# A change to a kernel

A Trainium2 kernel in Tile. Each change is traced through the code before it is run; then its result is given, and at the end why.

## The inputs

From the reference program:

~~~python
D_MODEL = 1024
BATCH = 1
SEQ = 256
DEPTH = 1
MEM_LEN = 256
POOL_WIDTH = D_MODEL // 2
POOL_WINDOWS = (2, 4, 8, 16)
POOL_GROUP = POOL_WIDTH // len(POOL_WINDOWS)
ATTN_WIDTH = D_MODEL - POOL_WIDTH
ATTN_HEAD_DIM = 64
ATTN_HEADS = ATTN_WIDTH // ATTN_HEAD_DIM
IN_WIDTH = POOL_WIDTH + 3 * ATTN_WIDTH
MOBA_BLOCK = 256
MOBA_TOPK = 3
Q_CHUNK = 16
XATTN_HEADS = 4
XATTN_HEAD_DIM = D_MODEL // XATTN_HEADS
D_FF = -(-8 * D_MODEL // (3 * 256)) * 256
DEEPNORM_ALPHA = (2.0 * DEPTH) ** 0.25
DEEPNORM_BETA = (8.0 * DEPTH) ** -0.25
LN_EPS = 1e-5
kernel_name = "hymba_pool_moba_deepnorm_layer"
_drawn_inputs = setup_inputs
def setup_inputs(seed: int = 0) -> dict:
    key = jax.random.key(seed)
    ks = jax.random.split(key, 20)
    f32 = jnp.float32
    nrm = lambda k, shape, s: jax.random.normal(k, shape, f32) * s
    L, D = DEPTH, D_MODEL
    return {
        "x": nrm(ks[0], (BATCH, SEQ, D), 1.0),
        "mem": nrm(ks[1], (BATCH, MEM_LEN, D), 1.0),
        "w_in": nrm(ks[2], (L, D, IN_WIDTH), D ** -0.5),
        "w_pool": nrm(ks[3], (L, len(POOL_WINDOWS), POOL_GROUP, POOL_GROUP), POOL_GROUP ** -0.5),
        "pool_scale": 1.0 + nrm(ks[4], (L, POOL_WIDTH), 0.02),
        "w_out": nrm(ks[5], (L, D, D), D ** -0.5 * DEEPNORM_BETA),
        "ln1_g": 1.0 + nrm(ks[6], (L, D), 0.02),
        "ln1_b": nrm(ks[7], (L, D), 0.02),
        "w_xq": nrm(ks[8], (L, D, D), D ** -0.5),
        "w_xkv": nrm(ks[9], (L, D, 2 * D), D ** -0.5),
        "w_xo": nrm(ks[10], (L, D, D), D ** -0.5 * DEEPNORM_BETA),
        "ln2_g": 1.0 + nrm(ks[11], (L, D), 0.02),
        "ln2_b": nrm(ks[12], (L, D), 0.02),
        "w_gate": nrm(ks[13], (L, D, D_FF), D ** -0.5),
        "w_up": nrm(ks[14], (L, D, D_FF), D ** -0.5),
        "w_down": nrm(ks[15], (L, D_FF, D), D_FF ** -0.5 * DEEPNORM_BETA),
        "ln3_g": 1.0 + nrm(ks[16], (L, D), 0.02),
        "ln3_b": nrm(ks[17], (L, D), 0.02),
    }
def setup_inputs(seed=0):
    import zlib
    import numpy as np
    out = dict(_drawn_inputs(seed))
    spreads = {}
    factors = {'pool_scale': 8.0,
     'ln1_b': 2.761,
     'ln2_g': 2.728,
     'ln2_b': 2.769,
     'ln3_g': 2.861,
     'ln3_b': 2.874}
    for name, (base, spread) in spreads.items():
        noise = np.random.default_rng([zlib.crc32(name.encode()), seed]).standard_normal(out[name].shape)
        drawn = base * np.exp(spread * noise) if base else spread * noise
        out[name] = __import__('jax').numpy.asarray(drawn.astype(out[name].dtype))
    for name, factor in factors.items():
        out[name] = (out[name] * factor).astype(out[name].dtype)
    return out
~~~

## The kernel

This version passes the check below. Lines that stand in the diff are not repeated here, as marked.

~~~python
from contextlib import ExitStack
import concourse.bass as bass
import concourse.tile as tile
from concourse import mybir
from concourse.masks import make_identity
from concourse._compat import with_exitstack
F32 = mybir.dt.float32
F32R = mybir.dt.float32r
AF = mybir.ActivationFunctionType
OP = mybir.AluOpType
AX = mybir.AxisListType
P = 128
D = 1024
S = 256
# ... lines 15 to 21 stand in the diff
FB = DFF // P
NFC = DFF // CW
WINDOWS = (2, 4, 8, 16)
PADW = 16
# ... lines 26 to 35 stand in the diff
    ln1_g, ln1_b, w_xq, w_xkv, w_xo, ln2_g, ln2_b, w_gate, w_up, w_down, ln3_g, ln3_b, out,
):
    nc = tc.nc
    cp = ctx.enter_context(tc.tile_pool(name="const", bufs=1))
    wp = ctx.enter_context(tc.tile_pool(name="weights", bufs=W_BUFS))
    ap = ctx.enter_context(tc.tile_pool(name="acts", bufs=A8_BUFS))
# ... lines 42 to 56 stand in the diff
    nc.gpsimd.memset(tri, 0.0)
    nc.gpsimd.affine_select(
        out=tri[:, P:], in_=tri[:, P:], compare_op=OP.is_ge, fill=NEG, base=0,
        pattern=[[-1, P]], channel_multiplier=1,
    )
# ... lines 62 to 154 stand in the diff
        pss = [bank(f"ps{j}").rearrange("p (h s) -> p h s", h=2) for j in range(2)]
        for h in range(2):
            for j in range(2):
                hs = slice(j * HD, (j + 1) * HD)
# ... lines 159 to 173 stand in the diff
            q0, q1 = probs[hp // 2, 0, j][:, hp % 2], probs[hp // 2, 1, j][:, hp % 2]
            nc.tensor.transpose(p0[:, j, :P], q0[:, :P], ident)
            nc.tensor.transpose(p0[:, j, P:], q1[:, :P], ident)
            nc.tensor.transpose(p1[:, j, :], q1[:, P:], ident)
        s0 = sp.tile([P, 2, S], F32, name="s0", bufs=2)
# ... lines 179 to 212 stand in the diff
            nxt = sp.tile([P, PADW + S], F32, name="win", bufs=4)
            nc.vector.tensor_add(nxt[:, 2 * n - 1:], cur[:, 2 * n - 1:], cur[:, n - 1:PADW + S - n])
            cur, n = nxt, 2 * n
        nc.vector.tensor_mul(cur[:, PADW:2 * PADW], cur[:, PADW:2 * PADW], fac[:, g, :])
# ... lines 217 to 305 stand in the diff
            for kk in range(2):
# ... lines 307 to 402 stand in the diff
    import numpy as np
    import concourse.bacc as bacc
    from concourse.bass_utils import run_bass_kernel_spmd
    nc = bacc.Bacc("TRN2", target_bir_lowering=False, num_devices=1)
    arrays, args = {}, []
    for name in _INS:
        a = np.ascontiguousarray(inputs[name])
        a = a.reshape(a.shape[1:])
        arrays[f"in_{name}"] = a
        args.append(nc.dram_tensor(f"in_{name}", a.shape, mybir.dt.from_np(a.dtype), kind="ExternalInput").ap())
    args.append(nc.dram_tensor("out_0", (S, D), F32, kind="ExternalOutput").ap())
    with tile.TileContext(nc) as tc:
        decoder_layer(tc, *args)
    r = run_bass_kernel_spmd(nc, [arrays], core_ids=[0])
    return r.results[0]["out_0"].reshape(1, S, D)
~~~

## The check

Each version is built for the chip and then run in the instruction-level simulator with its race detector on. The run must end, and the outputs must be finite and agree with the reference within bounds. A version can fail by a data race, a semaphore race, a deadlock, NaN or inf, wrong values, a read of memory that it has not written, or a refusal by the build. The simulator fills memory that was never written with NaN and refuses most reads of bytes that still belong to an earlier tile. Tile gives a tile its slot at its first write; tiles of one tag take their slots in the order in which the code first writes them, while other ready work may be reordered; a deadlock over slots is found when the kernel is built.

## Change 1, to the kernel above

~~~diff
--- before.py
+++ after.py
@@ -15,7 +15,6 @@
 T = S // P
 KD = D // P
 CW = 256
-HEADS = 8
 HD = 64
 XH = 4
 DFF = 2816
@@ -26,10 +25,47 @@
 ALPHA = 2.0 ** 0.25
 EPS = 1e-5
 NEG = -3.0e38
-RAW_BUFS, W_BUFS = 5, 8
+RAW_BUFS, W_BUFS, AHEAD = 5, 8, 6
 A8_BUFS = 9
-LAST_T = 3
 PR_BUFS = 6
+def r32(t):
+    return t.bitcast(F32)
+class Stream:
+    def __init__(self, nc, pool):
+        self.nc, self.pool = nc, pool
+        self.src, self.tiles, self.notes = [], [], {}
+        self.used = 0
+    def add(self, src, parts=2):
+        n = src.shape[1] // parts
+        first = len(self.src)
+        self.src += [src[:, i * n:(i + 1) * n, :] for i in range(parts)]
+        return range(first, len(self.src))
+    def before(self, number, load):
+        self.notes.setdefault(number, []).append(load)
+    def prepare(self, upto):
+        nc = self.nc
+        while len(self.tiles) < min(upto, len(self.src)):
+            i = len(self.tiles)
+            for load in self.notes.pop(i, []):
+                load()
+            src = self.src[i]
+            raw = self.pool.tile(list(src.shape), F32, tag="raw", name=f"w{i}r", bufs=RAW_BUFS)
+            nc.sync.dma_start(raw, src)
+            hi = self.pool.tile(list(src.shape), F32R, tag="hi", name=f"w{i}h")
+            lo = self.pool.tile(list(src.shape), F32R, tag="lo", name=f"w{i}l")
+            nc.scalar.copy(hi, raw)
+            nc.vector.tensor_sub(lo, raw, r32(hi))
+            self.tiles.append((hi, lo))
+    def get(self, numbers, k):
+        n = self.src[numbers[0]].shape[1]
+        self.prepare(numbers[k // n] + 1)
+        hi, lo = self.tiles[numbers[k // n]]
+        return hi[:, k % n, :], lo[:, k % n, :]
+    def done(self, numbers, k):
+        n = self.src[numbers[0]].shape[1]
+        if k % n == n - 1:
+            self.used += 1
+            self.prepare(self.used + AHEAD)
 @with_exitstack
 def decoder_layer(
     ctx: ExitStack, tc: tile.TileContext, x, mem, w_in, w_pool, pool_scale, w_out,
@@ -42,15 +78,60 @@
     sp = ctx.enter_context(tc.tile_pool(name="small", bufs=3))
     pa = ctx.enter_context(tc.tile_pool(name="pacc", bufs=4, space=bass.MemoryType.PSUM))
     pb = ctx.enter_context(tc.tile_pool(name="pmisc", bufs=4, space=bass.MemoryType.PSUM))
+    ctx.enter_context(tc.manual_schedule())
     def a8(name, dt=F32):
         return ap.tile([P, KD, S], dt, tag="a8", name=name)
     def bank(name):
         return pb.tile([P, 512], F32, tag="b", name=name)
-    def r32(t):
-        return t.bitcast(F32)
+    def accbank(name):
+        return pa.tile([P, 512], F32, tag="acc", name=name)
+    ws = Stream(nc, wp)
+    def cols(w, c0, parts=2):
+        return ws.add(w[:, c0:c0 + CW].rearrange("(k p) n -> p k n", p=P), parts)
+    def rows(w, k0, c0):
+        return ws.add(w[k0 * P:(k0 + 2) * P, c0:c0 + D].rearrange("(k p) n -> p k n", p=P))
+    c_q = [cols(w_in, 512, 4), cols(w_in, 768)]
+    c_k = [cols(w_in, 1024 + c * CW) for c in range(2)]
+    c_v = [cols(w_in, 1536 + c * CW) for c in range(2)]
+    c_u = [cols(w_in, c * CW) for c in range(2)]
+    c_xk = [cols(w_xkv, c * CW) for c in range(4)]
+    c_mix = [rows(w_out, k, 0) for k in range(0, KD, 2)]
+    c_xv = [rows(w_xkv, k, D) for k in range(0, KD, 2)]
+    c_xq = [cols(w_xq, c * CW) for c in range(4)]
+    c_xo = [rows(w_xo, k, 0) for k in range(0, KD, 2)]
+    c_gu = [(cols(w_gate, c * CW), cols(w_up, c * CW)) for c in range(NFC)]
+    c_dn = [rows(w_down, k, 0) for k in range(0, FB, 2)]
     xt = ap.tile([P, T, D], F32, tag="a8", name="xt")
-    for t in range(T):
-        nc.sync.dma_start(xt[:, t, :], x[t * P:(t + 1) * P, :])
+    mt = ap.tile([P, T, D], F32, tag="a8", name="mt")
+    def load_x(c):
+        nc.sync.dma_start(xt[:, :, c * CW:(c + 1) * CW],
+                          x[:, c * CW:(c + 1) * CW].rearrange("(t p) d -> p t d", p=P))
+    def load_mem():
+        nc.sync.dma_start(mt, mem.rearrange("(t p) d -> p t d", p=P))
+    wpl = cp.tile([P, 4, P], F32, name="wpl")
+    psc = cp.tile([P, 4], F32, name="psc")
+    def load_pool():
+        nc.sync.dma_start(wpl, w_pool.rearrange("g c d -> c g d"))
+        with nc.allow_non_contiguous_dma(reason="512 scales"):
+            nc.sync.dma_start(psc, pool_scale.rearrange("(g d) -> d g", g=4))
+    gb = {}
+    def load_gb(i, g, b):
+        def load():
+            gb[i] = []
+            for v, tag in ((g, "g"), (b, "b")):
+                t = cp.tile([P, D], F32, tag=tag, name=f"{tag}{i}")
+                nc.sync.dma_start(t, v[None, :].to_broadcast([P, D]))
+                gb[i].append(t)
+        return load
+    load_x(0)
+    ws.before(c_q[0][1], lambda: load_x(1))
+    ws.before(c_q[0][2], lambda: load_x(2))
+    ws.before(c_q[0][3], lambda: load_x(3))
+    ws.before(c_v[1][0], load_mem)
+    ws.before(c_u[1][0], load_pool)
+    ws.before(c_mix[0][0], load_gb(1, ln1_g, ln1_b))
+    ws.before(c_xo[0][0], load_gb(2, ln2_g, ln2_b))
+    ws.before(c_dn[2][0], load_gb(3, ln3_g, ln3_b))
     ident = cp.tile([P, P], F32, name="ident")
     make_identity(nc, ident)
     tri = cp.tile([P, S], F32, name="tri")
@@ -62,93 +143,105 @@
     cnt = cp.tile([P, PADW], F32, name="cnt")
     nc.gpsimd.iota(cnt, pattern=[[1, PADW]], base=1, channel_multiplier=0,
                    allow_small_or_imprecise_dtypes=True)
-    fac = cp.tile([P, 4, PADW], F32, name="fac")
-    for g, w in enumerate(WINDOWS):
-        nc.vector.tensor_scalar(fac[:, g, :], cnt, float(w), 1.0 / w, op0=OP.min, op1=OP.mult)
-    nc.vector.reciprocal(fac, fac)
     mhalf = cp.tile([P, 1], F32, name="mhalf")
     nc.gpsimd.memset(mhalf, -0.5)
     upad = cp.tile([P, 4, PADW + S], F32, name="upad")
     nc.gpsimd.memset(upad[:, :, :PADW], 0.0)
-    def split(src, shape, name):
-        n = shape[1] // 2
-        his, los = [], []
-        for i in range(2):
-            sh = [shape[0], n, shape[2]]
-            raw = wp.tile(sh, F32, tag="raw", name=name + "_r", bufs=RAW_BUFS)
-            nc.sync.dma_start(raw, src[:, i * n:(i + 1) * n, :])
-            hi = wp.tile(sh, F32R, tag="hi", name=name + "_h")
-            lo = wp.tile(sh, F32R, tag="lo", name=name + "_l")
-            nc.scalar.copy(hi, raw)
-            nc.vector.tensor_sub(lo, raw, r32(hi))
-            his.append(hi)
-            los.append(lo)
-        return his, los
-    def at(parts, k):
-        n = parts[0].shape[1]
-        return parts[k // n][:, k % n, :]
-    def cols(w, c0, name):
-        return split(w[:, c0:c0 + CW].rearrange("(k p) n -> p k n", p=P), [P, KD, CW], name)
-    def rows(w, k0, c0, name):
-        return split(w[k0 * P:(k0 + 2) * P, c0:c0 + D].rearrange("(k p) n -> p k n", p=P),
-                     [P, 2, D], name)
-    def three(ps, wa, wb, xa, xb, start, stop):
-        nc.tensor.matmul(ps, wa, xa, start=start, stop=False)
-        nc.tensor.matmul(ps, wa, xb, start=False, stop=False)
-        nc.tensor.matmul(ps, wb, xa, start=False, stop=stop)
-    def proj_t(ps, w, f, xT):
-        (wh, wl), (xh, xl) = w, xT
-        s = slice(f * P, (f + 1) * P)
+    fac = cp.tile([P, 4, PADW], F32, name="fac")
+    def three(ps, w, y, start, stop):
+        (wa, wb), (ya, yb) = w, y
+        nc.tensor.matmul(ps, wa, ya, start=start, stop=False)
+        nc.tensor.matmul(ps, wa, yb, start=False, stop=False)
+        nc.tensor.matmul(ps, wb, ya, start=False, stop=stop)
+    def pair(hl, *ix):
+        return hl[0][ix], hl[1][ix]
+    ALL = slice(None)
+    def proj_t(pss, numbers, yT, last=True):
+        for f in range(2):
+            for k in range(KD):
+                hi, lo = ws.get(numbers, k)
+                s = slice(f * P, (f + 1) * P)
+                three(pss[f], (hi[:, s], lo[:, s]), pair(yT, ALL, k), k == 0, k == KD - 1)
+                if f == 1 and last:
+                    ws.done(numbers, k)
+                yield
+    def proj_n(ps, numbers, yT, t, last=True):
         for k in range(KD):
-            three(ps, at(wh, k)[:, s], at(wl, k)[:, s], xh[:, k, :], xl[:, k, :], k == 0, k == KD - 1)
-    def proj_n(accs, chunks, xT, ts, first, last):
-        xh, xl = xT
+            three(ps, pair(yT, ALL, k, slice(t * P, (t + 1) * P)), ws.get(numbers, k), k == 0, k == KD - 1)
+            if last:
+                ws.done(numbers, k)
+            yield
+    def proj_rows(acc, chunks, get, ts, ns, first, last, free):
         nk = 2 * len(chunks)
-        for c, (k0, (wh, wl)) in enumerate(chunks):
+        for c, (k0, numbers) in enumerate(chunks):
             for t in ts:
-                tsl = slice(t * P, (t + 1) * P)
                 for j in range(2):
-                    for n in range(2):
-                        ns = slice(n * 512, (n + 1) * 512)
-                        k = k0 + j
-                        i = 2 * c + j
-                        three(accs[t][n], xh[:, k, tsl], xl[:, k, tsl], at(wh, j)[:, ns], at(wl, j)[:, ns],
-                              first and i == 0, last and i == nk - 1)
-    def transposed(dst, tok, t, name):
-        h, l = dst
+                    i = 2 * c + j
+                    y = pair(get(k0 + j), ALL, slice(t * P, (t + 1) * P))
+                    hi, lo = ws.get(numbers, j)
+                    for n in ns:
+                        s = slice(n * 512, (n + 1) * 512)
+                        three(acc[t][n], y, (hi[:, s], lo[:, s]), first and i == 0, last and i == nk - 1)
+                    if free and t == ts[-1]:
+                        ws.done(numbers, j)
+                    yield
+    def run(gen, n=None):
+        while n is None or n > 0:
+            if next(gen, gen) is gen:
+                return False
+            n = None if n is None else n - 1
+        return True
+    def split(h, l, ps, scale=None):
+        nc.scalar.copy(h, ps)
+        nc.vector.tensor_sub(l, ps, r32(h))
+    def transpose_tok(dst, tok, t, k0):
+        ps = bank("tp")
+        for k in range(4):
+            nc.tensor.transpose(ps[:, k * P:(k + 1) * P], tok[:, (k0 + k) * P:(k0 + k + 1) * P], ident)
         ts = slice(t * P, (t + 1) * P)
-        for k0 in range(0, KD, 4):
-            ps = bank(name)
-            for k in range(4):
-                nc.tensor.transpose(ps[:, k * P:(k + 1) * P], tok[:, (k0 + k) * P:(k0 + k + 1) * P], ident)
-            v = ps.rearrange("p (k t) -> p k t", k=4)
-            nc.scalar.copy(h[:, k0:k0 + 4, ts], v)
-            nc.vector.tensor_sub(l[:, k0:k0 + 4, ts], v, r32(h[:, k0:k0 + 4, ts]))
+        split(dst[0][:, k0:k0 + 4, ts], dst[1][:, k0:k0 + 4, ts], ps.rearrange("p (k t) -> p k t", k=4))
     xT = (a8("xTh", F32R), a8("xTl", F32R))
-    for t in range(T):
-        transposed(xT, xt[:, t, :], t, "xtp")
     qkT = a8("qkT")
     qT, kT = qkT[:, 0:4, :], qkT[:, 4:8, :]
-    vt = cp.tile([P, T, 512], F32, name="vt")
-    for dst, c0, sc in ((qT, 512, HD ** -0.5), (kT, 1024, 1.0)):
-        for c in range(2):
-            w = cols(w_in, c0 + c * CW, "wqk")
-            ps = bank("pqk").rearrange("p (f t) -> p f t", f=2)
+    pss = [accbank(f"pq{f}")[:, :S] for f in range(2)]
+    for c in range(4):
+        ws.prepare(c + 1)
+        ps = bank("tx").rearrange("p (k t) -> p k t", k=2)
+        for k in range(2):
+            for t in range(T):
+                nc.tensor.transpose(ps[:, k, t * P:(t + 1) * P],
+                                    xt[:, t, (2 * c + k) * P:(2 * c + k + 1) * P], ident)
+        split(xT[0][:, 2 * c:2 * c + 2, :], xT[1][:, 2 * c:2 * c + 2, :], ps)
+        for k in range(2 * c, 2 * c + 2):
+            hi, lo = ws.get(c_q[0], k)
             for f in range(2):
-                proj_t(ps[:, f, :], w, f, xT)
-            nc.scalar.mul(dst[:, 2 * c:2 * c + 2, :], ps, sc)
-    def softmax(pt, nh, name):
-        mx = sp.tile([P, 4], F32, name="mx")
-        nc.vector.tensor_reduce(mx[:, :nh], pt, op=OP.max, axis=AX.X, negate=True)
-        return mx
-    def exps(dst, src, mx, nh):
-        sm = sp.tile([P, 4], F32, name="sm")
-        for j in range(nh):
+                s = slice(f * P, (f + 1) * P)
+                three(pss[f], (hi[:, s], lo[:, s]), pair(xT, ALL, k), k == 0, k == KD - 1)
+            ws.done(c_q[0], k)
+    for f in range(2):
+        nc.scalar.mul(qT[:, f, :], pss[f], HD ** -0.5)
+    for dst, numbers, sc in ((qT[:, 2:4, :], c_q[1], HD ** -0.5), (kT[:, 0:2, :], c_k[0], 1.0),
+                             (kT[:, 2:4, :], c_k[1], 1.0)):
+        ps = accbank("pqk").rearrange("p (f t) -> p f t", f=2)
+        run(proj_t([ps[:, f, :] for f in range(2)], numbers, xT))
+        nc.scalar.mul(dst, ps, sc)
+    for g, w in enumerate(WINDOWS):
+        nc.vector.tensor_scalar(fac[:, g, :], cnt, float(w), 1.0 / w, op0=OP.min, op1=OP.mult)
+    nc.vector.reciprocal(fac, fac)
+    def exps(dst, src, mx):
+        sm = sp.tile([P, 2], F32, name="sm", bufs=6)
+        for j in range(2):
             nc.scalar.activation(dst[:, j, :], src[:, j, :], AF.Exp, bias=mx[:, j:j + 1], scale=1.0,
                                  accum_out=sm[:, j:j + 1])
-        nc.vector.reciprocal(sm[:, :nh], sm[:, :nh])
-        for j in range(nh):
+        return sm
+    def scaled(dst, sm):
+        nc.vector.reciprocal(sm, sm)
+        for j in range(2):
             nc.vector.tensor_scalar(dst[:, j, :], dst[:, j, :], sm[:, j:j + 1], None, op0=OP.mult)
+    def negmax(src):
+        mx = sp.tile([P, 2], F32, name="mx", bufs=6)
+        nc.vector.tensor_reduce(mx, src, op=OP.max, axis=AX.X, negate=True)
+        return mx
     probs = {}
     def scores(hq, t):
         w = (t + 1) * P
@@ -159,15 +252,18 @@
                 hp = 2 * hq + h
                 nc.tensor.matmul(pss[j][:, h, :w], qT[hs, hp, t * P:(t + 1) * P], kT[hs, hp, :w],
                                  start=True, stop=True)
+        todo = []
         for j in range(2):
-            pr = sp.tile([P, 2, S], F32, name="pr", bufs=PR_BUFS)
-            nc.vector.tensor_add(pr[:, :, :w], pss[j][:, :, :w],
-                                 tri[:, None, S - w:].to_broadcast([P, 2, w]))
-            mx = softmax(pr[:, :, :w], 2, "a")
-            exps(pr[:, :, :w], pr[:, :, :w], mx, 2)
+            pr = sp.tile([P, 2, S], F32, name="pr", bufs=PR_BUFS)[:, :, :w]
+            nc.vector.tensor_add(pr, pss[j][:, :, :w], tri[:, None, S - w:].to_broadcast([P, 2, w]))
+            mx = negmax(pr)
+            todo.append((pr, exps(pr, pr, mx)))
             probs[hq, t, j] = pr
+        for pr, sm in todo:
+            scaled(pr, sm)
     cT = (a8("cTh", F32R), a8("cTl", F32R))
-    def attend(hp):
+    pts = {}
+    def probs_t(hp):
         p0 = bank("pt0").rearrange("p (j t) -> p j t", j=2)
         p1 = bank("pt1")[:, :S].rearrange("p (j t) -> p j t", j=2)
         for j in range(2):
@@ -179,34 +275,19 @@
         s1 = sp.tile([P, 2, P], F32, name="s1", bufs=2)
         nc.vector.tensor_copy(s0, p0)
         nc.scalar.copy(s1, p1)
+        pts[hp] = s0, s1
+    vt = cp.tile([P, T, 512], F32, name="vt")
+    def attend(hp):
+        s0, s1 = pts[hp]
         po = bank("po")
         for j in range(2):
             hs = slice(j * HD, (j + 1) * HD)
             vs = slice((2 * hp + j) * HD, (2 * hp + j + 1) * HD)
             nc.tensor.matmul(po[hs, :S], vt[:, 0, vs], s0[:, j, :], start=True, stop=False)
             nc.tensor.matmul(po[hs, P:S], vt[:, 1, vs], s1[:, j, :], start=False, stop=True)
-        nc.scalar.copy(cT[0][:, 4 + hp, :], po[:, :S])
-        nc.vector.tensor_sub(cT[1][:, 4 + hp, :], po[:, :S], r32(cT[0][:, 4 + hp, :]))
-    for c in range(2):
-        w = cols(w_in, 1536 + c * CW, "wv")
-        ps = bank("pv").rearrange("p (t n) -> p t n", t=2)
-        for t in range(T):
-            ts = slice(t * P, (t + 1) * P)
-            for k in range(KD):
-                three(ps[:, t, :], xT[0][:, k, ts], xT[1][:, k, ts], at(w[0], k), at(w[1], k),
-                      k == 0, k == KD - 1)
-        nc.scalar.copy(vt[:, :, c * CW:(c + 1) * CW], ps)
-    for hq in range(2):
-        for t in range(T):
-            scores(hq, t)
-        for h in range(2):
-            attend(2 * hq + h)
-    wpl = cp.tile([P, 4, P], F32, name="wpl")
-    nc.sync.dma_start(wpl, w_pool.rearrange("g c d -> c g d"))
-    psc = cp.tile([P, 4], F32, name="psc")
-    with nc.allow_non_contiguous_dma(reason="512 scales"):
-        nc.sync.dma_start(psc, pool_scale.rearrange("(g d) -> d g", g=4))
-    def pool_group(g):
+        split(cT[0][:, 4 + hp, :], cT[1][:, 4 + hp, :], po[:, :S])
+    pooled = {}
+    def windows(g):
         w = WINDOWS[g]
         cur, n = upad[:, g, :], 1
         while n < w:
@@ -217,89 +298,140 @@
         pl = sp.tile([P, S], F32, tag="win", name="pl", bufs=4)
         nc.vector.scalar_tensor_tensor(pl, cur[:, PADW:], 1.0 / w, upad[:, g, PADW:],
                                        op0=OP.mult, op1=OP.subtract)
+        pooled[g] = pl
+    def mix_pool(g):
         pm = bank("pm")
-        nc.tensor.matmul(pm[:, :S], wpl[:, g, :], pl, start=True, stop=True)
+        nc.tensor.matmul(pm[:, :S], wpl[:, g, :], pooled[g], start=True, stop=True)
         nc.scalar.activation(cT[0][:, g, :], pm[:, :S], AF.Copy, bias=0.0, scale=psc[:, g:g + 1])
         nc.vector.scalar_tensor_tensor(cT[1][:, g, :], pm[:, :S], psc[:, g:g + 1],
                                        r32(cT[0][:, g, :]), op0=OP.mult, op1=OP.subtract)
-    for c in range(2):
-        w = cols(w_in, c * CW, "wu")
-        ps = bank("pu").rearrange("p (f t) -> p f t", f=2)
-        for f in range(2):
-            proj_t(ps[:, f, :], w, f, xT)
-        nc.scalar.copy(upad[:, 2 * c:2 * c + 2, PADW:], ps)
-        for f in range(2):
-            pool_group(2 * c + f)
-    mt = ap.tile([P, T, D], F32, tag="a8", name="mt")
+    def do_v():
+        for c in range(2):
+            ps = accbank("pv").rearrange("p (t n) -> p t n", t=2)
+            for t in range(T):
+                yield from proj_n(ps[:, t, :], c_v[c], xT, t, t == T - 1)
+            nc.scalar.copy(vt[:, :, c * CW:(c + 1) * CW], ps)
+    def do_u():
+        for c in range(2):
+            ps = accbank("pu").rearrange("p (f t) -> p f t", f=2)
+            yield from proj_t([ps[:, f, :] for f in range(2)], c_u[c], xT)
+            nc.scalar.copy(upad[:, 2 * c:2 * c + 2, PADW:], ps)
+            for f in range(2):
+                windows(2 * c + f)
+    mT = (a8("mTh", F32R), a8("mTl", F32R))
+    xkT = a8("xkT")
+    def do_xk():
+        for c in range(4):
+            ps = accbank("pxk").rearrange("p (f t) -> p f t", f=2)
+            yield from proj_t([ps[:, f, :] for f in range(2)], c_xk[c], mT)
+            nc.scalar.copy(xkT[:, 2 * c:2 * c + 2, :], ps)
+    v, u, xk = do_v(), do_u(), do_xk()
+    scores(0, 0)
+    run(v, 4)
+    scores(0, 1)
+    run(v)
+    probs_t(0)
+    run(u, 4)
+    probs_t(1)
+    run(u, 4)
+    scores(1, 0)
+    attend(0)
+    run(u, 4)
+    scores(1, 1)
+    attend(1)
+    run(u)
     for t in range(T):
-        nc.sync.dma_start(mt[:, t, :], mem[t * P:(t + 1) * P, :])
-    mT = (a8("mTh", F32R), a8("mTl", F32R))
+        transpose_tok(mT, mt[:, t, :], t, 0)
     for t in range(T):
-        transposed(mT, mt[:, t, :], t, "mtp")
-    xkT = a8("xkT")
-    for c in range(4):
-        w = cols(w_xkv, c * CW, "wxk")
-        ps = bank("pxk").rearrange("p (f t) -> p f t", f=2)
-        for f in range(2):
-            proj_t(ps[:, f, :], w, f, mT)
-        nc.scalar.copy(xkT[:, 2 * c:2 * c + 2, :], ps)
-    def bcast(v, name, tag):
-        t = cp.tile([P, D], F32, tag=tag, name=name)
-        nc.sync.dma_start(t, v[None, :].to_broadcast([P, D]))
-        return t
-    def norm(dst, tok, acc, g, b, after=None):
-        r = sp.tile([P, D], F32, name="r", bufs=2)
-        dst = r if dst is None else dst
-        st = sp.tile([P, 2, 6], F32, name="st")
-        for n in range(2):
+        transpose_tok(mT, mt[:, t, :], t, 4)
+    run(xk, 4)
+    probs_t(2)
+    mix_pool(0)
+    run(xk, 6)
+    probs_t(3)
+    mix_pool(1)
+    run(xk, 6)
+    attend(2)
+    run(xk, 6)
+    attend(3)
+    mix_pool(2)
+    run(xk, 10)
+    mix_pool(3)
+    run(xk)
+    class Norm:
+        def __init__(self, i, tok, acc, dst=None):
+            self.i, self.tok, self.acc = i, tok, acc
+            self.r = sp.tile([P, D], F32, name="r", bufs=2)
+            self.dst = self.r if dst is None else dst
+            self.st = sp.tile([P, 2, 6], F32, name="st")
+        def add(self, n):
             ns = slice(n * 512, (n + 1) * 512)
-            nc.vector.scalar_tensor_tensor(r[:, ns], tok[:, ns], ALPHA, acc[n], op0=OP.mult, op1=OP.add)
-            nc.vector.bn_stats(st[:, n, :], r[:, ns])
-        mv = sp.tile([P, 2], F32, name="mv")
-        nc.vector.bn_aggr(mv, st)
-        rs = sp.tile([P, 1], F32, name="rs")
-        nc.vector.tensor_scalar(rs, mv[:, 1:2], EPS, None, op0=OP.add)
-        nc.gpsimd.tensor_tensor(rs, rs, mhalf, op=OP.pow)
-        for n in range(2):
+            nc.vector.scalar_tensor_tensor(self.r[:, ns], self.tok[:, ns], ALPHA, self.acc[n],
+                                           op0=OP.mult, op1=OP.add)
+            nc.vector.bn_stats(self.st[:, n, :], self.r[:, ns])
+        def stats(self):
+            self.mv = sp.tile([P, 2], F32, name="mv")
+            nc.vector.bn_aggr(self.mv, self.st)
+            self.rs = sp.tile([P, 1], F32, name="rs")
+            nc.vector.tensor_scalar(self.rs, self.mv[:, 1:2], EPS, None, op0=OP.add)
+            nc.gpsimd.tensor_tensor(self.rs, self.rs, mhalf, op=OP.pow)
+        def scale(self, n):
             ns = slice(n * 512, (n + 1) * 512)
-            nc.vector.scalar_tensor_tensor(r[:, ns], r[:, ns], mv[:, 0:1], g[:, ns],
+            g, b = gb[self.i]
+            nc.vector.scalar_tensor_tensor(self.r[:, ns], self.r[:, ns], self.mv[:, 0:1], g[:, ns],
                                            op0=OP.subtract, op1=OP.mult)
-            nc.vector.scalar_tensor_tensor(dst[:, ns], r[:, ns], rs, b[:, ns],
+            nc.vector.scalar_tensor_tensor(self.dst[:, ns], self.r[:, ns], self.rs, b[:, ns],
                                            op0=OP.mult, op1=OP.add)
-            if after is not None:
-                after(r, ns)
-    def accs(name):
-        return [[pa.tile([P, 512], F32, tag="acc", name=f"{name}{t}{n}") for n in range(2)] for t in range(T)]
-    def natural(w, c0, nk, xT, name, tail):
-        acc = accs(name)
-        chunks = [(k, rows(w, k, c0, "w" + name)) for k in range(0, nk, 2)] if tail is None else None
-        return acc, chunks
-    def project(w, c0, nk, xT, name, tail):
-        acc = accs(name)
-        ks = list(range(0, nk, 2))
-        head, rest = ks[:len(ks) - tail], ks[len(ks) - tail:]
-        for i, k in enumerate(head):
-            proj_n(acc, [(k, rows(w, k, c0, "w" + name))], xT, range(T), i == 0, not rest and i == len(head) - 1)
-        held = [(k, rows(w, k, c0, "w" + name)) for k in rest]
+    def project(chunks, get, held, norms):
+        acc = [[accbank(f"acc{t}{n}") for n in range(2)] for t in range(T)]
+        numbered = [(2 * i, c) for i, c in enumerate(chunks)]
+        head, rest = numbered[:len(chunks) - held], numbered[len(chunks) - held:]
+        if head:
+            yield from proj_rows(acc, head, get, range(T), range(2), True, False, True)
         for t in range(T):
-            if held:
-                proj_n(acc, held, xT, [t], not head, True)
-        return acc
-    g1, b1 = bcast(ln1_g, "g1", "g"), bcast(ln1_b, "b1", "b")
-    acc = project(w_out, 0, KD, cT, "mix", 2)
+            norm = norms(t, acc[t])
+            for n in range(2):
+                yield from proj_rows(acc, rest, get, [t], [n], not head, True, t == T - 1 and n == 1)
+                norm.add(n)
+            norm.stats()
+            yield norm
+    def normed(gen):
+        for got in gen:
+            if got is not None:
+                return got
     h1 = ap.tile([P, T, D], F32, tag="a8", name="h1")
+    mix = project(c_mix, lambda k: (cT[0][:, k], cT[1][:, k]), 2,
+                  lambda t, acc: Norm(1, xt[:, t, :], acc, h1[:, t, :]))
+    n0 = normed(mix)
+    for n in range(2):
+        n0.scale(n)
+    n1 = normed(mix)
+    run(mix)
+    for n in range(2):
+        n1.scale(n)
     h1T = (a8("h1Th", F32R), a8("h1Tl", F32R))
+    xv = ap.tile([P, T, D], F32, tag="a8", name="xv")
+    def do_xv():
+        acc = [[accbank(f"xv{t}{n}") for n in range(2)] for t in range(T)]
+        yield from proj_rows(acc, [(2 * i, c) for i, c in enumerate(c_xv)], lambda k: (mT[0][:, k], mT[1][:, k]),
+                             range(T), range(2), True, True, True)
+        for t in range(T):
+            for n in range(2):
+                nc.scalar.copy(xv[:, t, n * 512:(n + 1) * 512], acc[t][n])
+    gv = do_xv()
+    run(gv, 8)
     for t in range(T):
-        norm(h1[:, t, :], xt[:, t, :], acc[t], g1, b1)
-        transposed(h1T, h1[:, t, :], t, "h1tp")
-    xv = ap.tile([P, T, D], F32, tag="a8", name="xv")
-    acc = project(w_xkv, D, KD, mT, "xv", 0)
-    for t in range(T):
-        for n in range(2):
-            nc.scalar.copy(xv[:, t, n * 512:(n + 1) * 512], acc[t][n])
+        for k0 in (0, 4):
+            transpose_tok(h1T, h1[:, t, :], t, k0)
+            run(gv, 2)
+    run(gv)
     xqT = a8("xqT")
     oT = (a8("oTh", F32R), a8("oTl", F32R))
-    xpr = {}
+    xpr, xpt = {}, {}
+    def do_xq(h):
+        ps = accbank("pxq").rearrange("p (f t) -> p f t", f=2)
+        yield from proj_t([ps[:, f, :] for f in range(2)], c_xq[h], h1T)
+        nc.scalar.mul(xqT[:, 2 * h:2 * h + 2, :], ps, 256 ** -0.5)
     def xscores(h):
         ps = bank("xs").rearrange("p (t s) -> p t s", t=2)
         for t in range(T):
@@ -307,96 +439,102 @@
                 nc.tensor.matmul(ps[:, t, :], xqT[:, 2 * h + kk, t * P:(t + 1) * P], xkT[:, 2 * h + kk, :],
                                  start=kk == 0, stop=kk == 1)
         pr = sp.tile([P, 2, S], F32, name="xpr", tag="pr", bufs=PR_BUFS)
-        mx = softmax(ps, 2, "x")
-        exps(pr, ps, mx, 2)
+        scaled(pr, exps(pr, ps, negmax(ps)))
         xpr[h] = pr
-    def xattend(h):
+    def xprobs_t(h):
         pp = bank("xpt").rearrange("p (s t) -> p s t", s=2)
         for s in range(2):
             for t in range(T):
                 nc.tensor.transpose(pp[:, s, t * P:(t + 1) * P], xpr[h][:, t, s * P:(s + 1) * P], ident)
         st = sp.tile([P, 2, S], F32, name="xst", tag="s0", bufs=2)
         nc.vector.tensor_copy(st, pp)
+        xpt[h] = st
+    def xattend(h):
         po = bank("xo").rearrange("p (d t) -> p d t", d=2)
         for dd in range(2):
             for s in range(2):
                 c = h * 256 + dd * P
-                nc.tensor.matmul(po[:, dd, :], xv[:, s, c:c + P], st[:, s, :], start=s == 0, stop=s == 1)
-        nc.scalar.copy(oT[0][:, 2 * h:2 * h + 2, :], po)
-        nc.vector.tensor_sub(oT[1][:, 2 * h:2 * h + 2, :], po, r32(oT[0][:, 2 * h:2 * h + 2, :]))
-    for h in range(XH):
-        w = cols(w_xq, h * CW, "wxq")
-        ps = bank("pxq").rearrange("p (f t) -> p f t", f=2)
-        for f in range(2):
-            proj_t(ps[:, f, :], w, f, h1T)
-        nc.scalar.mul(xqT[:, 2 * h:2 * h + 2, :], ps, 256 ** -0.5)
-        xscores(h)
-        if h:
-            xattend(h - 1)
-    xattend(XH - 1)
-    g2, b2 = bcast(ln2_g, "g2", "g"), bcast(ln2_b, "b2", "b")
-    acc = project(w_xo, 0, KD, oT, "xo", LAST_T)
+                nc.tensor.matmul(po[:, dd, :], xv[:, s, c:c + P], xpt[h][:, s, :], start=s == 0, stop=s == 1)
+        split(oT[0][:, 2 * h:2 * h + 2, :], oT[1][:, 2 * h:2 * h + 2, :], po)
+    xq = [do_xq(h) for h in range(XH)]
+    run(xq[0])
+    run(xq[1], 4)
+    xscores(0)
+    run(xq[1])
+    run(xq[2], 4)
+    xscores(1)
+    run(xq[2], 6)
+    xprobs_t(0)
+    run(xq[2])
+    run(xq[3], 4)
+    xscores(2)
+    xattend(0)
+    run(xq[3], 6)
+    xprobs_t(1)
+    run(xq[3])
     h2 = ap.tile([P, T, D], F32, tag="a8", name="h2")
+    xo = project(c_xo, lambda k: (oT[0][:, k], oT[1][:, k]), 2,
+                 lambda t, acc: Norm(2, h1[:, t, :], acc, h2[:, t, :]))
+    xattend(1)
+    xprobs_t(2)
+    run(xo, 3)
+    xscores(3)
+    xattend(2)
+    run(xo, 5)
+    xprobs_t(3)
+    xattend(3)
     h2T = (a8("h2Th", F32R), a8("h2Tl", F32R))
-    for t in range(T):
-        norm(h2[:, t, :], h1[:, t, :], acc[t], g2, b2)
-        transposed(h2T, h2[:, t, :], t, "h2tp")
     gT = [(a8(f"gTh{i}", F32R), a8(f"gTl{i}", F32R)) for i in range(3)]
-    def gslot(f):
-        return gT[f // KD][0][:, f % KD], gT[f // KD][1][:, f % KD]
-    wg, wu = cols(w_gate, 0, "wg"), cols(w_up, 0, "wu")
-    for t in range(T):
-        ts = slice(t * P, (t + 1) * P)
-        ps = bank("pgn")
-        for i, w in enumerate((wg, wu)):
-            for k in range(KD):
-                three(ps[:, i * CW:(i + 1) * CW], h2T[0][:, k, ts], h2T[1][:, k, ts], at(w[0], k), at(w[1], k),
-                      k == 0, k == KD - 1)
-        sg = sp.tile([P, 512], F32, tag="pr", name="sg", bufs=PR_BUFS)
-        nc.scalar.activation(sg[:, :CW], ps[:, :CW], AF.Silu, bias=0.0, scale=1.0)
-        nc.vector.tensor_mul(sg[:, :CW], sg[:, :CW], ps[:, CW:])
+    n0 = normed(xo)
+    for n in range(2):
+        n0.scale(n)
+    n1 = normed(xo)
+    run(xo)
+    for k0 in (0, 4):
+        transpose_tok(h2T, h2[:, 0, :], 0, k0)
+    def first_gu(t):
+        ps = accbank("pgn")
+        for i, numbers in enumerate(c_gu[0]):
+            yield from proj_n(ps[:, i * CW:(i + 1) * CW], numbers, h2T, t, t == T - 1)
+        sg = sp.tile([P, 512], F32, tag="pr", name="sg", bufs=PR_BUFS)[:, :CW]
+        nc.scalar.activation(sg, ps[:, :CW], AF.Silu, bias=0.0, scale=1.0)
+        nc.vector.tensor_mul(sg, sg, ps[:, CW:])
+        yield sg
+    def first_gu_t(t, sg):
         pt = bank("pgt")
         for f in range(2):
             nc.tensor.transpose(pt[:, f * P:(f + 1) * P], sg[:, f * P:(f + 1) * P], ident)
-        v = pt[:, :CW].rearrange("p (f t) -> p f t", f=2)
-        nc.scalar.copy(gT[0][0][:, 0:2, ts], v)
-        nc.vector.tensor_sub(gT[0][1][:, 0:2, ts], v, r32(gT[0][0][:, 0:2, ts]))
+        ts = slice(t * P, (t + 1) * P)
+        split(gT[0][0][:, 0:2, ts], gT[0][1][:, 0:2, ts], pt[:, :CW].rearrange("p (f t) -> p f t", f=2))
+    for n in range(2):
+        n1.scale(n)
+    sg0 = normed(first_gu(0))
+    for k0 in (0, 4):
+        transpose_tok(h2T, h2[:, 1, :], 1, k0)
+    gu1 = first_gu(1)
+    run(gu1, 4)
+    first_gu_t(0, sg0)
+    sg1 = normed(gu1)
     for c in range(1, NFC):
-        wg, wu = cols(w_gate, c * CW, "wg"), cols(w_up, c * CW, "wu")
-        pg = bank("pg").rearrange("p (f t) -> p f t", f=2)
+        pg = accbank("pg").rearrange("p (f t) -> p f t", f=2)
         pu = bank("pu").rearrange("p (f t) -> p f t", f=2)
-        for f in range(2):
-            proj_t(pg[:, f, :], wg, f, h2T)
-        for f in range(2):
-            proj_t(pu[:, f, :], wu, f, h2T)
+        run(proj_t([pg[:, f, :] for f in range(2)], c_gu[c][0], h2T))
+        if c == 1:
+            first_gu_t(1, sg1)
+        run(proj_t([pu[:, f, :] for f in range(2)], c_gu[c][1], h2T))
         sg = sp.tile([P, 2, S], F32, name="sgt", tag="pr", bufs=PR_BUFS)
         nc.scalar.activation(sg, pg, AF.Silu, bias=0.0, scale=1.0)
         nc.vector.tensor_mul(sg, sg, pu)
         i, f = divmod(2 * c, KD)
-        nc.scalar.copy(gT[i][0][:, f:f + 2, :], sg)
-        nc.vector.tensor_sub(gT[i][1][:, f:f + 2, :], sg, r32(gT[i][0][:, f:f + 2, :]))
-    g3, b3 = bcast(ln3_g, "g3", "g"), bcast(ln3_b, "b3", "b")
-    acc = accs("dn")
-    ks = list(range(0, FB, 2))
-    def down(chunks, ts, first, last):
-        for c, (k0, (wh, wl)) in enumerate(chunks):
-            for t in ts:
-                tsl = slice(t * P, (t + 1) * P)
-                for j in range(2):
-                    gh, gl = gslot(k0 + j)
-                    for n in range(2):
-                        ns = slice(n * 512, (n + 1) * 512)
-                        i = 2 * c + j
-                        three(acc[t][n], gh[:, tsl], gl[:, tsl], at(wh, j)[:, ns], at(wl, j)[:, ns],
-                              first and i == 0, last and i == 2 * len(chunks) - 1)
-    for k in ks[:-LAST_T]:
-        down([(k, rows(w_down, k, 0, "wd"))], range(T), k == 0, False)
-    held = [(k, rows(w_down, k, 0, "wd")) for k in ks[-LAST_T:]]
+        split(gT[i][0][:, f:f + 2, :], gT[i][1][:, f:f + 2, :], sg)
+    dn = project(c_dn, lambda k: (gT[k // KD][0][:, k % KD], gT[k // KD][1][:, k % KD]), 3,
+                 lambda t, acc: Norm(3, h2[:, t, :], acc))
     for t in range(T):
-        down(held, [t], False, True)
-        def store(r, ns, t=t):
-            nc.sync.dma_start(out[t * P:(t + 1) * P, ns], r[:, ns])
-        norm(None, h2[:, t, :], acc[t], g3, b3, store)
+        norm = normed(dn)
+        for n in range(2):
+            norm.scale(n)
+            nc.sync.dma_start(out[t * P:(t + 1) * P, n * 512:(n + 1) * 512], norm.r[:, n * 512:(n + 1) * 512])
+    run(dn)
 _INS = ["x", "mem", "w_in", "w_pool", "pool_scale", "w_out", "ln1_g", "ln1_b", "w_xq", "w_xkv", "w_xo",
         "ln2_g", "ln2_b", "w_gate", "w_up", "w_down", "ln3_g", "ln3_b"]
 def kernel(**inputs):
~~~

### Trace

1. The diff by hunk.
- Constants: HEADS and LAST_T go, AHEAD = 6 arrives; RAW_BUFS 5, W_BUFS 8, A8_BUFS 9 and PR_BUFS 6 stay.
- `Stream`: numbered weight pieces through tags raw, hi and lo, with `before` hooks for the other loads.
- Head: `tc.manual_schedule()`, `accbank` on the four `pacc` banks, x loaded by column quarters, `mt`, `wpl`, `psc` and the norm vectors loaded from hooks.
- Projections become generators, with `run` and `normed` to advance them.
- Softmax is split into `negmax`, `exps`, `scaled`; `attend` into `probs_t` and `attend`; `pool_group` into `windows` and `mix_pool`.
- `Norm` and `project` reshape the residual, normalisation and held-weight work; `xv`, cross attention, gate/up and down are interleaved anew.

2. Weight stream. Is a piece evicted while needed? `cols` with 2 parts gives [128,4,256], with 4 parts [128,2,256]; `rows` gives [128,1,1024]. `get` picks `numbers[k // n]`: k=0 piece 0, k=4 piece 1, k=7 piece 1. `done` calls `self.prepare(self.used + AHEAD)`, so unfinished prepared pieces number at most 6 of 8 hi slots. The largest held set is `c_dn` with three chunks, six pieces, exactly 6; its last is prepared by then. Consumption order q, k, v, u, xk, mix, xv, xq, xo, gu, dn matches the `add` order. Raw slots are freed by the split of the same piece. No stall arises here.

3. Hooks. Is anything read before its load? Quarter 0 is loaded directly; at c=0 the `done` after k=1 prepares pieces up to 6, which fires quarters 1 to 3. `load_mem` fires before piece 12, ahead of the `mt` transposes. `load_pool` fires before `c_u[1][0]`, ahead of `mix_pool`. `load_gb(2, ...)` fires during xq, after `n1.scale` of norm 1, so the one-slot g and b tags can turn over. `load_gb(3, ...)` fires near the end of gate/up, after the second norm's scales. Every reader follows its writer in the code.

4. Tag a8, nine slots, by first write: xt, xTh, xTl, qkT, mt, cTh, cTl, then mTh, mTl make nine. xkT is tenth, first written after the first eight-piece pass of xk... correction: after the first xk block of 16 steps; by then xT ended with u and qkT with `scores(1, 1)`, and mt is also free. Later h1, h1T, xv, xqT, oT and h2 stay within nine; h2 + h2T (2) + gT (6) is exactly nine, h1 having ended with the last `norm.add` of xo. The tag holds.

5. PSUM. Does a start clear another open group? `pq0` and `pq1` are interleaved over k but lie in separate banks. `proj_t` finishes f=0 before f=1 in one bank; `proj_n` likewise finishes one half before the other. The Trainium skill's PSUM page says a first matmul clears written-bits over the whole bank and quadrants, not data; a finished half keeps its values. In `project` each acc[t][n] has its own bank, start only at i==0 of the head, and the rest uses `not head` = False. The four acc slots are free at mix, xv and xo, since the preceding pxk, norm reads and pxq evacuations come earlier in code.

6. Tags pr, s0, s1. `scores(0,0)`, `(0,1)`, `(1,0)` fill six pr slots; `probs_t(0)` and `probs_t(1)` already stand before `scores(1, 0)`, so `scores(1, 1)` finds the first two free. s0 and s1 hold two: probs_t 0 and 1, attend 0 and 1, then probs_t 2 and 3. xst: transposed 0, attended 0, transposed 1, and so on. These turn over.

7. Tag win. In `windows`, the unchanged line is `nxt = sp.tile([P, PADW + S], F32, name="win", bufs=4)` and the result is `pl = sp.tile([P, S], F32, tag="win", name="pl", bufs=4)`. The name stands as the tag, as s0 and pr are shared with `tag="s0"` and `tag="pr"` tiles. Formerly `pool_group` consumed pl with its matmul at once. Now `pooled[g] = pl` lives until `mix_pool(g)`. How many slots are needed?
- g=0, w=2: one nxt, then pl0. Left live: pl0.
- g=1, w=4: nxt a, nxt b, then pl1. Peak three; left live: pl0, pl1.
- g=2, w=8: a and b give four live; a ends, c takes its slot; b ends, pl2 takes that one. Left live: pl0, pl1, pl2.
- g=3, w=16: a takes slot four. The next trip `nc.vector.tensor_add(nxt[:, 2 * n - 1:], cur[:, 2 * n - 1:], cur[:, n - 1:PADW + S - n])` writes b while reading a: a fifth slot.

8. Can a slot come free first? All four `windows` calls sit in `do_u`, completed by `run(u)`. The first reader of pl0 is the matmul in `mix_pool(0)`, which stands after `run(u)`, the mT transposes, `run(xk, 4)` and `probs_t(2)`. `ctx.enter_context(tc.manual_schedule())` points to code order being kept. The b write waits for the release of pl0, which needs `mix_pool(0)`, whose place is behind b. Tile a cannot be released, since b's own add reads it. This is a slot cycle. Two doubts remain: a scheduler free to lift the ready pool matmul could escape, and a tag taken from the variable `nxt` would leave pl with four slots of its own, which suffices.

9. Remaining places. `run(xo, 3)` touches k=0 and 1, from `xattend(0)`; `run(xo, 5)` reaches k=2 and 3, from `xattend(1)`; the held half follows `xattend(3)`. `normed` returns out of a for loop, but `mix`, `xo`, `dn` and `gu1` stay referenced, so they resume. `first_gu(0)` is dropped after its last yield, with nothing left to do. `first_gu_t(1, sg1)` precedes the down projection. The pow on GpSimd works in SBUF only. The values agree with the old algebra.

10. Weighing. Weights, a8, PSUM and loads hold on the printed lines. The win tag asks for five slots where four exist, at the second doubling of the window-16 group, with all releases later in a manually ordered program. Forecast: the build reports a deadlock over slots before any value is computed.

Verdict before the run: it deadlocks (chance of passing: 9 in 100).

### Result

The version deadlocked.

~~~text
DeadlockException: Deadlock detected!
Tile w29r_1130 (needed by I-1131, InstDMACopy from kernel.py::53) is waiting for a slot of tag 'raw' of pool 'weights' (bufs=5); all of that tag's slots are held by w24r_962, w25r_980, w26r_1046, w27r_1064, w28r_1112.
Tile win_856 (needed by I-857, InstTensorTensor from kernel.py::295) is waiting for a slot of tag 'win' (without tag= or offset=, a tile's tag is its name) of pool 'small' (bufs=4); all of that tag's slots are held by pl_774, pl_781, pl_852, win_854.
If the tiles on a line above must be live at the same time, raise bufs= for their tag or give some of them another tag.
  line 552, in kernel: with tile.TileContext(nc) as tc:
~~~

## Trying a fix

Steps 7 and 8 found this: win_856 is tile b of group 3; pl_774, pl_781, pl_852 and win_854 are pl0, pl1, pl2 and a. The w29r_1130 line likely follows, its holders' splits standing behind I-857. Freeing pl0 before windows(3) also avoids extra SBUF.

~~~diff
--- before.py
+++ after.py
@@ -340,4 +340,6 @@
     scores(1, 1)
     attend(1)
+    run(u, 8)
+    mix_pool(0)
     run(u)
     for t in range(T):
@@ -347,5 +349,4 @@
     run(xk, 4)
     probs_t(2)
-    mix_pool(0)
     run(xk, 6)
     probs_t(3)
~~~

Twelve steps of u precede the new `run(u, 8)`, so it stops at step 20, with windows 0 and 1 done. `mix_pool(0)` then frees pl0, and group 3 peaks at pl1, pl2, a and b: four slots. `wpl` is loaded by then, and no byte of SBUF is added; a fifth win slot would add 1088 bytes per partition to an almost full memory. The remaining risk is a second fault hidden later in the order. Chance of passing: 88 in 100.

The patched version passed the check.

The run confirms that freeing pl0 before group 3 lets the check pass; it was not run on a chip. The patch cures the fault for the check, with four `win` slots still enough. It gives up part of the planned interleaving: `mix_pool(0)` now stands inside the second u projection instead of among the xk steps. No other place needs mending. That memory is "almost full" is arithmetic which no run tested.

## Why change 1 failed

The deciding rule comes from the message: a tag needs at least as many slots as it has tiles live at the same time, and a tile without `tag=` or `offset=` counts under its name. Before the change `pool_group` ran the matmul on `pl` at once, so no `pl` of an earlier group had to stay live while a later group's chain took its slots.

On a chip. The build stops while the instructions are being ordered, so no program exists and nothing reaches a chip.

The trace in hindsight. The forecast before the run was right. Steps 7 and 8 decided it, and the message names the holders and the waiting second `nxt` that they predict.

The result settles both doubts of step 8: the tag is the name `win`, and no pool matmul was lifted ahead. Step 8's manual ordering rested on a guess about `manual_schedule()`. The patched version moves only `mix_pool(0)` in code order and passes, which fits that guess.

To carry over. When a change moves a tile's last reader behind later first writes of the same tag, count the tiles still held at each of those writes plus the temporaries live at that moment against `bufs`, taking a tile without `tag=` or `offset=` under its name.
